# A change to a kernel

A Trainium2 kernel in raw Bass. Each change is traced through the code before it is run; then its result is given, and at the end why.

## The inputs

From the reference program:

~~~python
D_MODEL = 1024
BATCH = 1
SEQ = 256
DEPTH = 1
D_MIX = D_MODEL
D_CONF = D_MIX // 4
D_ATT = D_MIX // 4
D_SC = D_MIX // 4
D_POOL = D_MIX - D_CONF - D_ATT - D_SC
HEAD_DIM = 64
N_ATT_HEADS = D_ATT // HEAD_DIM
CONF_KERNEL = 31
SC_KERNEL = 3
POOL_WINDOWS = (2, 4, 8, 16)
N_POOL_GROUPS = len(POOL_WINDOWS)
POOL_GROUP_DIM = D_POOL // N_POOL_GROUPS
D_FF = 4 * D_MODEL
D_PLE = 256
Q_BLOCK = 128
EPS = 1e-6
SPLITS = (2 * D_CONF, D_ATT, D_ATT, D_ATT, N_ATT_HEADS, D_SC, D_SC, D_SC, D_POOL)
D_IN = sum(SPLITS)
SPLIT_IDX = tuple(int(s) for s in np.cumsum(SPLITS)[:-1])
DEPTH_2 = 2
N_EVEN = (DEPTH_2 + 1) // 2
N_ODD = DEPTH_2 // 2
ROPE_THETA = 10000.0
MLA_HEADS = 8
MLA_Q_LORA = 384
MLA_KV_LORA = 256
MLA_NOPE = 64
MLA_ROPE = 32
MLA_V = 64
DIFF_HEADS = 4
DIFF_HD = 64
DIFF_V = 2 * DIFF_HD
A_IN = MLA_Q_LORA + MLA_KV_LORA + MLA_ROPE + 2 * DIFF_HEADS * 2 * DIFF_HD + DIFF_HEADS * DIFF_V
A_MIX = MLA_HEADS * MLA_V + DIFF_HEADS * DIFF_V
SSM_HEADS = 8
def setup_inputs(seed=0):
    out = dict(first_inputs(seed))
    for name, value in second_inputs(seed + 1).items():
        if name != "x":
            out[name + "_2"] = value
    return out
def setup_inputs(seed=0):
    import zlib
    import numpy as np
    out = dict(_drawn_inputs(seed))
    spreads = {}
    factors = {'b_forget': 8.0,
     'conf_ln_g': 2.872,
     'conf_ln_b': 7.677,
     'pool_scale': 2.773,
     'g_ple_pre': 5.235,
     'a_q_norm_2': 8.0,
     'a_kv_norm_2': 8.0,
     'a_lq1_2': 5.757,
     'a_lk1_2': 200.0,
     'a_subln_2': 9.11,
     's_conv_b_2': 6.762,
     's_d_2': 200.0,
     's_norm_2': 39.65,
     'h_g_norm_2': 72.714,
     'h_lower_bound_2': 8.0,
     'norm_ffn_2': 5.936,
     'a_lq2_2': 5.433,
     'a_lk2_2': 4.901,
     's_dt_bias_2': 8.0,
     's_a_log_2': 8.0}
    for name, (base, spread) in spreads.items():
        noise = np.random.default_rng([zlib.crc32(name.encode()), seed]).standard_normal(out[name].shape)
        drawn = base * np.exp(spread * noise) if base else spread * noise
        out[name] = jnp.asarray(drawn.astype(out[name].dtype))
    for name, factor in factors.items():
        out[name] = (out[name] * factor).astype(out[name].dtype)
    return out
~~~

## The kernel

This version passes the check below. Parts that the changes do not touch are left out, as marked.

~~~python
from contextlib import ExitStack
import numpy as np
import concourse.bass as bass
from concourse import mybir
ALU = mybir.AluOpType
ACT = mybir.ActivationFunctionType
F32 = mybir.dt.float32
F32R = mybir.dt.float32r
BF16 = mybir.dt.bfloat16
I32 = mybir.dt.int32
AX = mybir.AxisListType.X
EPS = 1e-6
# ... lines 13 to 15 left out
NW = 4
SCN = 11136
# ... lines 18 to 58 left out
    def up(self, name, *step):
        s, by = STEPS_OF.get(name, name), 16 if name.startswith("dma") else 1
        n = self.now.get(s, 0) + by
        self.now[s] = n
        assert self.value.setdefault((name, step), n) == n, (name, step)
        return self.semaphore(s), by
    def at(self, name, *step):
        return self.semaphore(STEPS_OF.get(name, name)), self.value[name, step] if self.filled else 1
# ... lines 67 to 74 left out
HALF = (slice(0, 512), slice(512, 1024))
def tokens(tb):
    return slice(128 * tb, 128 * tb + 128)
def program(nc, D, out):
    with ExitStack() as ctx:
        def sb(name, shape, dt=F32):
            return ctx.enter_context(nc.sbuf_tensor(name, shape, dt))
# ... lines 82 to 87 left out
        up, at = tally.up, tally.at
        ps = [ctx.enter_context(nc.psum_tensor(f"ps{i}", [128, 512], F32)) for i in range(8)]
        cst = sb("cst", [128, C_N])
        prm = sb("prm", [128, P_N])
        rows = sb("rows", [128, 2, 1024])
        srow = sb("srow", [128, 264])
        h = sb("h", [128, 2, 1024])
        xf = sb("xf", [128, 8, 256])
        xhl = sb("xhl", [128, 8, 2, 256], F32R)
        xh, xl = (xhl[:, :, i, :] for i in range(2))
        hs = sb("hs", [128, 2, 1024])
# ... lines 99 to 106 stand in the diff
        fh_f, fl_f = (nc.alloc_sbuf_tensor_at(f"fs{i}", [128, 1536], F32, offset=at_f + 6144 * i) for i in range(2))
        f6, l6 = (y[:, :, :].rearrange("p a (k n) -> p (a k) n", k=2) for y in (fh, fl))
        idb = sb("idb", [128, 128], BF16)
        mab = sb("mab", [128, 128], BF16)
        mtb = sb("mtb", [128, 128], BF16)
        st = sb("st", [128, 96])
        at_s = nc.sbuf_base
        SC = sb("SC", [128, SCN])
# ... lines 115 to 119 left out
        class Scratch:
            def __init__(self):
                self.at = 0
            def __call__(self, *dims):
                n = int(np.prod(dims))
                v = SC[:, self.at:self.at + n]
# ... lines 126 to 143 left out
        vs = sc(2, 256)
# ... lines 145 to 147 left out
        pv = sc(2, 256)
# ... lines 149 to 205 left out
        slots = []
# ... lines 207 to 216 left out
        SEG = {"a": 0, "b": 256, "q": 512, "k": 768, "v": 1024, "h": 1284, "sb": 1540, "c": 1796, "p": 2052}
        S = {}
        for n in ("a", "b", "q", "k", "v", "p", "h", "c", "sb"):
            S[n] = cols(w_in, SEG[n], 256)
        S["out"] = {i: krows(D["w_out"], 2 * i, 2) for i in (3, 2, 1, 0)}
        def mlp_slots(n, ups, down):
            got = [[] for _ in range(n)]
            for j in range(n + 3):
                if j < n:
                    got[j] += [cols(w, 256 * j, 256) for w in ups]
# ... lines 227 to 229 left out
        UP, DOWN = {}, {}
# ... lines 231 to 247 left out
        S["hq"] = [cols(sw, 1544 + 256 * i, 256) for i in range(2)]
        S["hg"] = [kcols(sw, 4 * i, 4, 3080, 512) for i in range(2)]
        S["sout"] = {i: krows(D["s_w_out_2"], 2 * i, 2) for i in (0, 1, 2, 3)}
        UP["f1"], DOWN["f1"] = mlp_slots(11, [D["ffn_gate_1"], D["ffn_up_1"]], D["ffn_down_1"])
        def halves_ready(i):
            return at("dve_lo", i)
# ... lines 254 to 262 stand in the diff
        ACC = {1: ((6, 0), (7, 2)), 2: ((6, 0), (3, 1)), 3: ((7, 2), (3, 1)), 4: ((4, 2), (7, 3)), 5: ((7, 1), (0, 2)),
               6: ((5, 2), (7, 1)), 7: ((7, 6), (0, 2))}
        TURN = {0: ((0, 1), (2, 3)), 1: ((4, 5), (6, 0)), 2: ((7, 2), (4, 5)), 3: ((6, 0), (6, 0)), 4: ((1, 0), (4, 2)),
                5: ((6, 5), (6, 5)), 6: ((6, 0), (5, 2))}
        LAST = {1: S["out"][0], 2: DOWN["ff"][15], 3: S["gate"][3], 4: S["aout"][1], 5: DOWN["f0"][10], 6: S["sout"][3],
                7: DOWN["f1"][10]}
        def sums_ready(n, tb, half):
            return at("pe_slot", LAST[n]) if (tb, half) == (1, 1) else at("pe_sums", n, tb, half)
        HEADS = {"ff": 4, "f0": 2, "f1": 2}
        HEAD = {"ff": ((3, 1), (4, 5)), "f0": ((6, 5), (1, 0)), "f1": ((3, 4), (6, 0))}
        RING = {"ff": ((7, 2), (4, 5)), "f0": ((3, 4), (6, 5)), "f1": ((1, 5), (3, 4))}
        NORM = {"ff": 1, "f0": 4, "f1": 6}
        def steps(i):
            if i >= 8:
                return ("logits", "exp", "scale", "turn", "mix")
            return ("logits", "exp", "scale") + (("sub", "turn", "mix", "norm", "back") if i % 2 else ())
# ... lines 279 to 289 left out
        def tensor(e):
            def mm(o, a, b, start, stop):
                return e.matmul(o, a, b, start=start, stop=stop, skip_group_check=True)
# ... lines 293 to 296 left out
            def turn(o, x):
                return e.transpose(o, x, C(C_ID))
            def weight(i):
                return [y.rearrange("p (k n) -> p k n", k=slots[i][1]) for y in (high_of(i), low_of(i))]
            def feat(i, o):
                wH, wL = weight(i)
                kt, nt = slots[i][1], slots[i][2] // 128
                e.wait_ge(*at("act_high", i))
                for t in range(nt):
                    c, y = slice(128 * t, 128 * t + 128), o[:, 256 * t:256 * t + 256]
                    for x in (xh, xl):
                        for k in range(kt):
                            mm(y, wH[:, k, c], x[:, k, :], x is xh and k == 0, False)
                    if t == 0:
                        e.wait_ge(*halves_ready(i))
                    for k in range(kt):
                        d = mm(y, wL[:, k, c], xh[:, k, :], False, k == kt - 1)
                d.then_inc(*up("pe_slot", i))
            def feat_parts(i, banks):
                wH, wL = weight(i)
                kt = slots[i][1]
                e.wait_ge(*at("act_high", i))
                for t in range(2):
                    c = slice(128 * t, 128 * t + 128)
                    for k in range(kt):
                        mm(ps[banks[t]][:, :], wH[:, k, c], xhl[:, k, :, :], k == 0, False)
                    if t == 0:
                        e.wait_ge(*halves_ready(i))
                    for k in range(kt):
                        d = mm(ps[banks[t]][:, 0:256], wL[:, k, c], xh[:, k, :], False, k == kt - 1)
                d.then_inc(*up("pe_slot", i))
            def tok(i, outs, tb, k0=0, first=True, final=True, x=(xh, xl), x_low=None):
                wH, wL = weight(i)
                kt, s = slots[i][1], tokens(tb)
                if tb == 0:
                    e.wait_ge(*at("act_high", i))
                for o, c in outs:
                    for k in range(kt):
                        mm(o, x[0][:, k0 + k, s], wH[:, k, c], first and k == 0, False)
                if x_low:
                    e.wait_ge(*x_low)
                for o, c in outs:
                    for k in range(kt):
                        mm(o, x[1][:, k0 + k, s], wH[:, k, c], False, False)
                if tb == 0:
                    e.wait_ge(*halves_ready(i))
                for o, c in outs:
                    for k in range(kt):
# ... lines 345 to 350 stand in the diff
            def norm_turn(n, tb):
                for c in range(2):
                    e.wait_ge(*(at("act_hs", n, c) if (n, tb) == (0, 1) or (n, tb, c) == (3, 1, 1) else at("dve_hs", n, tb, c)))
                    for k in range(4):
                        d = turn(ps[TURN[n][tb][c]][:, 128 * k:128 * k + 128],
                                 hs[:, tb, 512 * c + 128 * k:512 * c + 128 * k + 128])
                    d.then_inc(*up("pe_turned", n, tb, c))
            def project(n, sl, i, tb, order, x_low=None):
                tok(sl[i], sums(n, tb), tb, 2 * i, i == order[0], False, x_low=x_low)
            def project_half(n, sl, i, tb, half, x_low=None):
                s, c, o = tokens(tb), HALF[half], ps[ACC[n][tb][half]][:, :]
                wH, wL = weight(sl[i])
                if (tb, half) == (0, 0):
                    e.wait_ge(*at("act_high", sl[i]))
                for k in range(2):
                    mm(o, xh[:, 2 * i + k, s], wH[:, k, c], False, False)
                if x_low:
                    e.wait_ge(*x_low)
                for k in range(2):
                    mm(o, xl[:, 2 * i + k, s], wH[:, k, c], False, False)
                if (tb, half) == (0, 0):
                    e.wait_ge(*halves_ready(sl[i]))
                for k in range(2):
                    d = mm(o, xh[:, 2 * i + k, s], wL[:, k, c], False, k == 1)
                d.then_inc(*(up("pe_slot", sl[i]) if (tb, half) == (1, 1) else up("pe_sums", n, tb, half)))
            def project_end(n, sl, tb, half, order, x_low=None):
                s, c, o = tokens(tb), HALF[half], ps[ACC[n][tb][half]][:, :]
                for i in order[2:]:
                    wH, wL = weight(sl[i])
                    if (tb, half) == (0, 0):
                        e.wait_ge(*at("act_high", sl[i]))
                    for x in (xh, xl):
                        if x is xl and i == order[2] and x_low:
                            e.wait_ge(*x_low)
                        for k in range(2):
                            mm(o, x[:, 2 * i + k, s], wH[:, k, c], False, False)
                    if (tb, half) == (0, 0):
                        e.wait_ge(*halves_ready(sl[i]))
                    for k in range(2):
                        d = mm(o, xh[:, 2 * i + k, s], wL[:, k, c], False, i == order[3] and k == 1)
                    if (tb, half) == (1, 1):
                        d.then_inc(*up("pe_slot", sl[i]))
                if (tb, half) != (1, 1):
                    d.then_inc(*up("pe_sums", n, tb, half))
            def logits(o, q_, k_, extra=None):
                for q, (lo, n) in enumerate(((0, 128), (128, 256))):
                    c = slice(128 * q, 128 * q + 128)
# ... lines 398 to 402 left out
            def turn_map(o, p):
                for j in range(3):
                    d = turn(o[:, 128 * j:128 * j + 128], p[:, 128 * j:128 * j + 128])
                return d
            def first_mixer():
# ... lines 408 to 413 left out
                norm_turn(0, 0)
                warm(2)
                norm_turn(0, 1)
                warm(5)
                e.wait_ge(*at("act_xh", 0, 1, 1))
                wH, wL = weight(S["a"])
                for n, (w, x) in enumerate(((wH, xh), (wH, xl), (wL, xh))):
                    for t in range(2):
                        if n == 0:
                            e.wait_ge(*(at("act_high", 0) if t else at("act_first_high")))
                        elif n == 2:
                            e.wait_ge(*(halves_ready(S["a"]) if t else at("dve_first_low")))
                        elif t == 0:
                            e.wait_ge(*at("dve_xl", 0, 1, 1))
                        for k in range(8):
                            d = mm(ps[(4, 2)[t]][:, 0:256], w[:, k, 128 * t:128 * t + 128], x[:, k, :], n == 0 and k == 0,
                                   n == 2 and k == 7)
                d.then_inc(*up("pe_slot", S["a"]))
                feat(S["b"], ps[5])
                e.wait_ge(*at("dma_wf", 1))
                for k in range(8):
                    d = mm(ps[6][0:36, 0:256], wf[:, k, :], xf[:, k, :], k == 0, k == 7)
# ... lines 436 to 446 stand in the diff
                for t in range(2):
                    o = ps[(5, 4)[t]]
                    if t == 1:
                        e.wait_ge(*at("dve_glu", 0))
                    for i in range(2):
                        for tb in range(2):
                            d = mm(o[:, 256 * i:256 * i + 256], pv[:, tb, 128 * t:128 * t + 128], band[:, 2 * t + i, tb, :],
# ... lines 454 to 462 left out
                def forget_mix(i):
                    o, p, c = ps[(1, 3, 5, 1)[i]], PTf[:, i % 3, :], slice(128 * (i // 2), 128 * (i // 2) + 128)
                    e.wait_ge(*at("act_forget_turned", i))
                    mm(o[:, 0:128], vs[:, 0, c], p[:, 0:128], True, True)
                    mm(o[:, 128:256], vs[:, 0, c], p[:, 128:256], True, False)
                    mm(o[:, 128:256], vs[:, 1, c], p[:, 256:384], False, True).then_inc(*up("pe_forget_mixed", i))
# ... lines 469 to 505 left out
                feat(S["sb"], ps[3])
# ... lines 507 to 536 left out
                project(1, sl, 2, 1, order)
                e.wait_ge(*at("dve_mix_low", 1, 1))
                project(1, sl, 1, 1, order)
                e.wait_ge(*at("dve_mix_low", 0, 1))
                norm_turn(1, 0)
                project_half(1, sl, 0, 1, 0)
                project_half(1, sl, 0, 1, 1)
# ... lines 544 to 559 stand in the diff
                    tok(down[j], [(ps[ACC[s_next][tb][c]][:, :], HALF[c]) for c in halves], tb, 0, j == 0, False, x)
                def down_end(tb, half):
                    for j in range(n - 3, n):
                        wH, wL = weight(down[j])
                        if (tb, half) == (0, 0):
                            e.wait_ge(*halves_ready(down[j]))
                            e.wait_ge(*at("dve_hidden_low", l, j))
                        for k in range(2):
                            c = slice(256 * k + 128 * tb, 256 * k + 128 * tb + 128)
                            d = mm3(ps[ACC[s_next][tb][half]][:, :], fh[:, j % 3, c], fl[:, j % 3, c], wH[:, k, HALF[half]],
                                    wL[:, k, HALF[half]], False, j == n - 1 and k == 1)
                        if (tb, half) == (1, 1):
                            d.then_inc(*up("pe_slot", down[j]))
                    if (tb, half) != (1, 1):
                        d.then_inc(*up("pe_sums", s_next, tb, half))
                def down_end_blocks():
                    for j in range(n - 3, n):
                        wH, wL = weight(down[j])
                        if gated and j == n - 2:
                            norm_turn(s_next, 0)
                        for half in range(2):
                            for k in range(2):
                                c = slice(256 * k + 128, 256 * k + 256)
                                d = mm3(ps[ACC[s_next][1][half]][:, :], fh[:, j % 3, c], fl[:, j % 3, c], wH[:, k, HALF[half]],
                                        wL[:, k, HALF[half]], False, j == n - 1 and k == 1)
                            if (j, half) == (n - 1, 0):
                                d.then_inc(*up("pe_sums", s_next, 1, 0))
# ... lines 587 to 608 stand in the diff
                    e.wait_ge(*at("dve_head", l, 1, 0))
                    head_turn(1, 0, 4, 7)
                    down_block(0, 0, (1,))
                    e.wait_ge(*at("dve_head", l, 1, 1))
                    head_turn(1, 4, 2, 2)
                    head_turn(0, 6, 2, 4)
                    head_turn(1, 6, 2, 5)
                    e.wait_ge(*at("dve_head_low", l, 1, 0))
                    down_block(0, 1)
                for j in range(head, n):
                    if gated:
                        if j > head:
# ... lines 621 to 627 stand in the diff
                    else:
                        if j < head + 2:
                            e.wait_ge(*at("dve_head_low", l, *((1, 4), (1, 6))[j - head]))
                        else:
# ... lines 632 to 638 stand in the diff
                            e.wait_ge(*at("dve_hidden_low", l, j - 3))
                        elif gated:
                            e.wait_ge(*at("dve_head_low", l, 1, 0))
                        else:
                            e.wait_ge(*at("dve_head_low", l, 1, 4 if j - 3 < 3 else 6))
                        down_block(j - 3, 0)
                        down_block(j - 3, 1)
                for half in range(2):
                    down_end(0, half)
                if l != "f1":
# ... lines 649 to 652 left out
            def gate():
                bank, order = ((4, 5), (6, 0)), (0, 1, 2, 3)
                e.wait_ge(*at("dve_p_low"))
                d = tok(S["proj"], [(ps[bank[0][c]][:, :], HALF[c]) for c in range(2)], 0, x=phl)
                d.then_inc(*up("pe_proj"))
                norm_turn(2, 0)
                tok(S["proj"], [(ps[bank[1][c]][:, :], HALF[c]) for c in range(2)], 1, x=phl)
                e.wait_ge(*at("act_xh", 2, 0, 1))
                for i in order[:3]:
                    project(3, S["gate"], i, 0, order, at("dve_xl", 2, 0, 1) if i == order[0] else None)
                e.wait_ge(*at("act_embed", 0, 1))
                norm_turn(2, 1)
# ... lines 665 to 667 left out
                for i in order[:3]:
                    project(3, S["gate"], i, 1, order, at("dve_xl", 2, 1, 1) if i == order[0] else None)
                project_half(3, S["gate"], 3, 1, 0)
                e.wait_ge(*at("act_embed", 1, 1))
                norm_turn(3, 0)
                project_half(3, S["gate"], 3, 1, 1)
            def wide(n, names, banks):
                todo = [(name, i) for name in names for i in range(2)]
                e.wait_ge(*at("act_xh", n, 0, 1))
                for tb in range(2):
                    for name, i in todo:
# ... lines 679 to 682 left out
                        d = tok(S[name][i], [(ps[banks[name][tb]][:, :], slice(0, 512))], tb, 4 * i, i == 0, i == 1,
                                x_low=at("dve_xl", n, tb, 1) if (name, i) == todo[0] else None)
# ... lines 685 to 688 left out
            def attention():
# ... lines 690 to 772 left out
                def map_back(i):
# ... lines 774 to 781 left out
                    for tb in range(2):
                        turn(ps[BACK_BANK[i][tb]][:, 0:128], on[:, i // 2 % 2, 128 * tb:128 * tb + 128]).then_inc(
# ... lines 784 to 807 left out
                wH, wL = weight(S["ukv"])
                e.wait_ge(*at("dve_latent_low", 1, 1))
                e.wait_ge(*halves_ready(S["ukv"]))
# ... lines 811 to 819 left out
                d.then_inc(*up("pe_slot", S["ukv"]))
# ... lines 821 to 862 left out
            def recurrent():
# ... lines 864 to 931 left out
                def gated(tb):
# ... lines 933 to 1013 left out
        def scalar(e):
# ... lines 1015 to 1023 left out
            def highs(upto):
                while high[0] <= min(upto, len(slots) - 1):
                    i = high[0]
                    e.wait_ge(*at(f"dma_raw{i % NRAW}", i))
                    if i >= NW:
                        e.wait_ge(*at("pe_slot", i - NW))
                    e.activation(high_of(i), raw_of(i), ACT.Copy).then_inc(*up("act_high", i))
                    high[0] += 1
            def norm_high(n, tb):
                for c in range(2):
                    e.wait_ge(*at("dve_xf", n, tb, c))
                    e.activation(xh[:, 4 * c:4 * c + 4, tokens(tb)], xf[:, 4 * c:4 * c + 4, tokens(tb)], ACT.Copy).then_inc(
                        *up("act_xh", n, tb, c))
            def part_high(t0, t1, tb, step):
                e.activation(xh[:, t0:t1, tokens(tb)], xf[:, t0:t1, tokens(tb)], ACT.Copy).then_inc(*up("act_part_high", *step))
# ... lines 1039 to 1074 left out
            def first_mixer():
# ... lines 1076 to 1083 left out
                for t in range(2):
                    x, y = (z.rearrange("p (k n) -> p k n", k=8)[:, :, 128 * t:128 * t + 128] for z in (raw_of(0), high_of(0)))
                    e.activation(y, x, ACT.Copy).then_inc(*(up("act_high", 0) if t else up("act_first_high")))
# ... lines 1087 to 1090 left out
                for i, (o, c) in enumerate(((idb, C_ID), (mab, C_MA), (mtb, C_MT))):
                    e.activation(o[:, :], C(c), ACT.Copy).then_inc(*up("act_masks", i))
                e.wait_ge(*at("pe_slot", S["b"]))
# ... lines 1094 to 1099 left out
                R = slice(0, 36)
# ... lines 1101 to 1105 left out
                e.wait_ge(*at("pe_slot", S["q"]))
                for i in range(2):
                    r = slice(64 * i, 64 * i + 64)
                    e.activation(qm.rearrange("p (t i) n -> p t i n", i=2)[r, :, i, :],
                                 ps[7][r, :].rearrange("p (t n) -> p t n", t=2), ACT.Copy, scale=0.125).then_inc(*up("act_q", i))
                taps(10, 12)
                e.wait_ge(*at("pe_slot", S["k"]))
# ... lines 1113 to 1122 stand in the diff
                e.activation(hsb, ps[3][:, :], ACT.Copy).then_inc(*up("act_short_h"))
                highs(9)
                taps(17, 19)
                for t in range(2):
                    e.wait_ge(*at("pe_band", t))
                    for i in range(2):
                        r = slice(64 * i, 64 * i + 64)
                        e.activation(dT[r, t, :], ps[(5, 4)[t]][r, 256 * i:256 * i + 256], ACT.Copy).then_inc(
# ... lines 1131 to 1137 left out
                def forget_turned(i):
# ... lines 1139 to 1141 left out
                    e.activation(PTf[:, i % 3, :], ps[(4, 5, 5, 4)[i]][:, 0:384], ACT.Copy).then_inc(*up("act_forget_turned", i))
                def forget_out(i):
                    r = slice(64 * (i % 2), 64 * (i % 2) + 64)
                    e.wait_ge(*at("pe_forget_mixed", i))
                    e.activation(xf[r, 2 + i // 2, :], ps[(1, 3, 5, 1)[i]][r, 0:256], ACT.Copy).then_inc(
# ... lines 1147 to 1173 left out
                e.wait_ge(*at("pe_slot", S["sb"]))
# ... lines 1175 to 1191 left out
                for t in range(2):
                    e.activation(csq[:, t, :], cacc[:, t, :], ACT.Silu, scale=P("ln_g", t), bias=P("ln_b", t)).then_inc(
# ... lines 1194 to 1200 left out
                e.activation(xf[:, 0:2, :], ps[3][:, :].rearrange("p (t n) -> p t n", t=2), ACT.Copy).then_inc(
# ... lines 1202 to 1210 left out
                highs(UP["ff"][2][0])
                post_squares(1, 1)
                highs(UP["ff"][3][0])
                norm_squares(1, 1)
            def ffn(l):
                ups, down, n, gated = UP[l], DOWN[l], len(DOWN[l]), l != "ff"
# ... lines 1217 to 1225 stand in the diff
                                 ACT.Copy).then_inc(*up("act_head_high", l, tb, t0))
                norm_high(s, 1)
                head_block(0)
                if gated:
                    highs(ups[0][1] + 3)
                    head_turned(0, 0, 4, 7)
                    highs(ups[1][1] + 3)
                else:
                    head_turned(0, 0, 4, 7)
                    head_turned(0, 4, 2, 2)
                    highs(ups[3][0] + 3)
                head_block(1)
                if gated:
                    highs(ups[2][1] + 3)
                    head_turned(1, 0, 4, 2)
                else:
# ... lines 1242 to 1244 left out
                    e.wait_ge(*at("pe_slot", down[0]))
                    head_turned(0, 6, 2, 4)
                    head_turned(1, 6, 2, 5)
                for j in range(head, n):
                    if j > head or not gated:
                        highs((down[j - 3] if j >= 3 else ups[j][-1]) + 3)
                    e.wait_ge(*at("dve_sum", l, j, 0, 1))
                    if j >= head + 2:
                        e.wait_ge(*at("dve_hidden", l, j - 2))
                    e.activation(rb[:, j % 2, :], (gsum if gated else usum)[:, j % 2, :],
                                 ACT.Silu if gated else ACT.Relu).then_inc(*up("act_hidden", l, j))
                    e.wait_ge(*at("dve_hidden", l, j))
                    if j >= 3:
                        e.wait_ge(*at("pe_slot", down[j - 3]))
                    e.activation(fh[:, j % 3, :], fb[:, j % 2, :], ACT.Copy).then_inc(*up("act_hidden_high", l, j))
                    if l == "ff" and j == n - 4:
                        e.wait_ge(*at("dma_pT"))
                        e.activation(phl[0][:, :, :], pT, ACT.Copy).then_inc(*up("act_p_high"))
                highs(down[n - 1] + 1)
            def gate():
                def embed(tb):
                    e.wait_ge(*(at("pe_slot", S["proj"]) if tb else at("pe_proj")))
                    for c in range(2):
                        e.activation(e0[:, tb, HALF[c]], ps[((4, 5), (6, 0))[tb][c]][:, :], ACT.Copy).then_inc(
# ... lines 1269 to 1296 left out
            def attention():
# ... lines 1298 to 1300 left out
                for j in range(2):
                    for tb in range(2):
                        s, v = tokens(tb), ps[((3, 7), (1, 2))[j][tb]][:, :].rearrange("p (k n) -> p k n", k=4)
                        e.wait_ge(*at("pe_roped", j, tb))
                        if j == 0:
                            for i in range(2):
                                r = slice(64 * i, 64 * i + 64)
                                e.activation(dqm.rearrange("p (k i) n -> p k i n", i=2)[r, :, i, s], v[r], ACT.Copy).then_inc(
                                    *up("act_dq", tb, i))
                        else:
                            e.activation(dkT[:, :, s], v, ACT.Copy).then_inc(*up("act_dk", tb))
# ... lines 1312 to 1314 left out
                e.wait_ge(*at("pe_slot", S["lat"][3]))
                for tb in range(2):
                    for c in range(2):
                        e.activation(lat[:, tb, 336 * c:336 * c + 336], ps[((4, 5), (6, 0))[tb][c]][:, 0:336], ACT.Copy).then_inc(
# ... lines 1319 to 1332 left out
                def map_turned(i):
# ... lines 1334 to 1342 left out
                    e.activation(o, ps[TURN_BANK[i]][:, 0:384], ACT.Copy).then_inc(*up("act_map_turned", i))
                def map_out(i):
# ... lines 1345 to 1352 left out
                    else:
                        r = slice(64 * (i % 2), 64 * (i % 2) + 64)
                        e.activation(xf[r, (i - 8) // 2, :], o[r, 0:256], ACT.Copy).then_inc(*up("act_latent_out", i))
# ... lines 1356 to 1362 left out
                e.wait_ge(*at("pe_slot", S["dv"][0]))
# ... lines 1364 to 1367 left out
                e.wait_ge(*at("pe_slot", S["dv"][1]))
                for tb in range(2):
                    e.activation(dvs[:, tb, :], ps[(3, 1)[tb]][:, :], ACT.Copy).then_inc(*up("act_dv", tb))
# ... lines 1371 to 1376 left out
                for i in range(2):
                    e.wait_ge(*at("pe_slot", S["uq"][i]))
                    e.wait_ge(*at("pe_latent_turned", 1, 1))
                    e.wait_ge(*at("dve_rope_read", "k", 1))
                    for tb in range(2):
                        v = ps[((7, 5), (6, 3))[tb][i]][:, 0:384].rearrange("p (a b) -> p a b", a=4)
                        o = qf[:, tb, 384 * i:384 * i + 384].rearrange("p (a b) -> p a b", a=4)
                        e.activation(o[:, :, 0:64], v[:, :, 0:64], ACT.Copy).then_inc(*up("act_q_latent", i, tb))
# ... lines 1385 to 1387 left out
                e.wait_ge(*at("pe_slot", S["ukv"]))
                for tb in range(2):
                    kv = kf[:, tb, :].rearrange("p (a b) -> p a b", a=8)
                    e.activation(kv[:, :, 0:64], ps[(7, 6)[tb]][:, :].rearrange("p (a b) -> p a b", a=8), ACT.Copy).then_inc(
                        *up("act_k_latent", tb))
                    e.activation(vm[:, tb, :], ps[(4, 5)[tb]][:, :], ACT.Copy).then_inc(*up("act_v_latent", tb))
                tick(6, do)
                for c in range(2):
                    for j, o in enumerate((qT, kT2)):
                        for tb in range(2):
                            e.wait_ge(*at("pe_qk_turned", j, tb, c))
                            e.activation(o[0:96, 4 * c:4 * c + 4, tokens(tb)],
                                         ps[((0, 7), (4, 6))[tb][j]][0:96, :].rearrange("p (k n) -> p k n", k=4),
                                         ACT.Copy).then_inc(*up("act_qk_turned", j, tb, c))
# ... lines 1402 to 1432 left out
            def between():
# ... lines 1434 to 1439 left out
            def recurrent():
# ... lines 1441 to 1444 left out
                def z_silu(tb):
                    e.wait_ge(*(at("pe_slot", S["z"][1]) if tb else at("pe_wide", "z")))
                    e.activation(sz[:, tb, :], ps[(3, 4)[tb]][:, :], ACT.Silu).then_inc(*up("act_z", tb))
                def hi_copy(tb):
                    e.wait_ge(*(at("pe_slot", S["hi"][1]) if tb else at("pe_wide", "hi")))
                    e.activation(hiv[:, tb, :], ps[(7, 1)[tb]][:, :], ACT.Copy).then_inc(*up("act_hi", tb))
# ... lines 1451 to 1460 left out
                for i in range(2):
                    v = ps[3 + i][:, :].rearrange("p (t n) -> p t n", t=2)
                    e.wait_ge(*at("pe_slot", S["hf"][i]))
# ... lines 1464 to 1468 left out
                def conv_silu(i):
                    for t in (2 * i, 2 * i + 1):
                        e.wait_ge(*at("dve_conv", t))
                        e.activation(xb[:, t, :], xb[:, t, :], ACT.Silu, bias=P("cb", t)).then_inc(*up("act_xb", t))
                for i in range(4):
                    e.wait_ge(*at("pe_slot", S["xbc"][i]))
                    e.activation(xf[:, 2 * i:2 * i + 2, :], ps[XBC_BANK[i]][:, :].rearrange("p (t n) -> p t n", t=2),
                                 ACT.Copy).then_inc(*up("act_xbc", i))
# ... lines 1477 to 1480 left out
                def queries(i):
                    e.wait_ge(*at("pe_slot", S["hq"][i]))
                    e.activation(hq[:, 2 * i:2 * i + 2, :], ps[(6, 0)[i]][:, :].rearrange("p (t n) -> p t n", t=2),
                                 ACT.Silu).then_inc(*up("act_hq", i))
# ... lines 1485 to 1503 left out
                e.activation(ST2, ps[7][:, :].rearrange("p (h n) -> p h n", h=4), ACT.Copy).then_inc(*up("act_between"))
# ... lines 1505 to 1520 left out
                for tb in range(2):
                    e.wait_ge(*(at("pe_slot", S["hg"][1]) if tb else at("pe_hg")))
                    e.activation(shg[:, tb, :], ps[(2, 5)[tb]][:, :], ACT.Silu).then_inc(*up("act_silu", tb))
# ... lines 1524 to 1557 left out
        def vector(e):
            low = [0]
            def lows(upto):
                while low[0] <= min(upto, len(slots) - 1):
                    i = low[0]
                    e.wait_ge(*at("act_high", i))
                    e.tensor_tensor(low_of(i), raw_of(i), high_of(i).bitcast(F32), ALU.subtract).then_inc(*up("dve_lo", i))
                    low[0] += 1
            def low_half(i, half):
# ... lines 1567 to 1569 left out
                if half == 0:
                    e.wait_ge(*at("act_high", i))
# ... lines 1572 to 1600 left out
            def norm_columns_low(n, tb):
                for c in range(2):
                    e.wait_ge(*at("act_xh", n, tb, c))
                    low_part(4 * c, 4 * c + 4, tb).then_inc(*up("dve_xl", n, tb, c))
# ... lines 1605 to 1648 left out
            def first_mixer():
# ... lines 1650 to 1665 left out
                for t in range(2):
                    x, y, z = (z.rearrange("p (k n) -> p k n", k=8)[:, :, 128 * t:128 * t + 128]
                               for z in (raw_of(0), high_of(0), low_of(0)))
                    e.wait_ge(*(at("act_high", 0) if t else at("act_first_high")))
# ... lines 1670 to 1716 left out
                def mix_low(i):
                    t0 = {3: 6, 2: 4, 0: 0, 1: 2}[i]
                    for tb in range(2):
                        e.wait_ge(*at("act_part_high", 1, i, tb))
                        low_part(t0, t0 + 2, tb).then_inc(*up("dve_mix_low", i, tb))
# ... lines 1722 to 1734 left out
                e.wait_ge(*at("pe_slot", S["c"]))
# ... lines 1736 to 1749 left out
                e.wait_ge(*at("pe_slot", S["sb"]))
# ... lines 1751 to 1777 left out
                lows(UP["ff"][2][0])
                norm_rows(1, 1)
                lows(UP["ff"][3][0])
            def ffn(l):
                ups, down, n, gated = UP[l], DOWN[l], len(DOWN[l]), l != "ff"
                head, s = HEADS[l], NORM[l]
# ... lines 1784 to 1792 stand in the diff
                            e.scalar_tensor_tensor(SC[:, f + 512 * k:f + 512 * k + 512], ps[HEAD[l][tb][k]][:, :], 0.0,
                                                   SC[:, r + 512 * k:r + 512 * k + 512], ALU.max, ALU.mult).then_inc(
                                *up("dve_head", l, tb, k))
                def head_turned(tb, t0, m, b):
                    s = tokens(tb)
                    e.wait_ge(*at("act_head_high", l, tb, t0))
                    e.tensor_tensor(l6[:, t0 % 6:t0 % 6 + m, s], ps[b][:, 0:128 * m].rearrange("p (k n) -> p k n", k=m),
                                    f6[:, t0 % 6:t0 % 6 + m, s].bitcast(F32), ALU.subtract).then_inc(
                        *up("dve_head_low", l, tb, t0))
                def add_parts(j, which, x, banks):
                    e.wait_ge(*at("pe_slot", ups[j][which]))
# ... lines 1804 to 1807 left out
                head_block(0)
                if gated:
                    lows(ups[0][1] + 3)
                    head_turned(0, 0, 4, 7)
                    lows(ups[1][1] + 3)
                    head_block(1)
                    lows(ups[2][1] + 2)
                    add_parts(head, 0, gsum, RING[l][0])
                    lows(ups[2][1] + 3)
                    head_turned(1, 0, 4, 2)
                    add_parts(head, 1, usum, RING[l][1])
                else:
                    head_turned(0, 0, 4, 7)
                    head_turned(0, 4, 2, 2)
                    lows(ups[3][0] + 2)
                    head_block(1)
                    lows(ups[3][0] + 3)
# ... lines 1825 to 1829 left out
                for j in range(head, n):
# ... lines 1831 to 1879 left out
            def attention():
# ... lines 1881 to 1898 left out
                for tb in range(2):
                    for j, n in enumerate(("dq", "dk")):
                        e.wait_ge(*(at("pe_slot", S[n][1]) if tb else at("pe_wide", n)))
# ... lines 1902 to 2014 left out
                def mix_low(i):
                    t0 = (0, 2, 4, 6)[i]
                    for tb in range(2):
                        e.wait_ge(*at("act_part_high", 4, i, tb))
                        low_part(t0, t0 + 2, tb).then_inc(*up("dve_mix2_low", i, tb))
# ... lines 2020 to 2045 left out
            def between():
# ... lines 2047 to 2057 left out
            def recurrent():
# ... lines 2059 to 2183 left out
                def gated_mean(tb):
# ... lines 2185 to 2188 left out
                    e.tensor_scalar(st[:, 28 + 4 * tb:32 + 4 * tb], st[:, 20 + 4 * tb:24 + 4 * tb], 1.0 / 128, EPS, ALU.mult,
                                    ALU.add).then_inc(*up("dve_mean", "gated", tb))
                def gated_out(tb):
                    e.wait_ge(*at("pool_rstd", "gated", tb))
# ... lines 2193 to 2280 left out
        def gpsimd(e):
# ... lines 2282 to 2298 left out
            e.wait_ge(*at("act_high", 3))
# ... lines 2300 to 2365 left out
        def sync(e):
            for tb in range(2):
                e.dma_start(h[:, tb, :], D["x"][tokens(tb), :]).then_inc(*up(f"dma_h{tb}"))
            e.dma_start(prm[:, :], D["prm"]).then_inc(*up("dma_prm"))
            e.dma_start(cst[:, 0:128], D["cst"][:, 0:128]).then_inc(*up("dma_ident"))
            for i, (src, kt, n) in enumerate(slots):
                if i >= NRAW:
                    e.wait_ge(*halves_ready(i - NRAW))
                e.dma_start(raw_of(i).rearrange("p (k n) -> p k n", k=kt), src).then_inc(*up(f"dma_raw{i % NRAW}", i))
            for tb in range(2):
                for c in range(2):
                    e.wait_ge(*(at("act_out", tb) if c else at("dve_out", tb)))
                    e.dma_start(out[tokens(tb), HALF[c]], hs[:, tb, HALF[c]]).then_inc(*up("dma_out", tb, c))
# ... lines 2379 to 2409 left out
    for dim, at in ((32, 0), (64, 32)):
        inv = (f(1) / np.power(f(10000.0), np.arange(0, dim, 2, dtype=f) / f(dim))).astype(f)
        ang = (pos[:, None] * inv[None, :]).astype(f)
        for tb in range(2):
# ... lines 2414 to 2477 left out
~~~

## The check

Each version is built for the chip and then run in the instruction-level simulator with its race detector on. The run must end, and the outputs must be finite and agree with the reference within bounds. A version can fail by a data race, a semaphore race, a deadlock, NaN or inf, wrong values, a read of memory that it has not written, or a refusal by the build. The simulator fills memory that was never written with NaN and refuses most reads of bytes that still belong to an earlier tile. The race detector takes semaphore waits and drains, with what follows from them, as order. Queue order serves between TensorE's matmuls and transposes, except in the row-tile case below; on another engine it does not order a compute instruction's write after an earlier compute instruction's read, whatever the distance. It also counts as data races, when nothing orders them, two engines on one PSUM bank and 32-partition quadrant, reads included; two matmuls from different row tiles of one tiling mode into one bank and quadrant; and two Pool instructions in which different Q7 cores both read or both write the same 16 partitions, the cores being counted from each operand's start partition. A wait on an engine's compute instruction covers its earlier compute instructions. Most reads of SBUF or PSUM bytes last written under another tensor's name are refused, padding included.

## Change 1, to the kernel above

~~~diff
--- before.py
+++ after.py
@@ -99,8 +99,7 @@
         hsf = hs[:, :, :].rearrange("p a b -> p (a b)")
         junk = sb("junk", [128, 1024])
         raw = [sb(f"raw{i}", [128, 2048]) for i in range(NRAW)]
-        wh = [sb(f"wh{i}", [128, 2048], F32R) for i in range(NW)]
-        wl = [sb(f"wl{i}", [128, 2048], F32R) for i in range(NW)]
+        wh, wl = (sb(n, [128, NW, 2048], F32R) for n in ("wh", "wl"))
         at_f = nc.sbuf_base
         fh = sb("fh", [128, 3, 512], F32R)
         fl = sb("fl", [128, 3, 512], F32R)
@@ -254,9 +253,14 @@
         def raw_of(i):
             return raw[i % NRAW][:, 0:slots[i][1] * slots[i][2]]
         def high_of(i):
-            return wh[i % NW][:, 0:slots[i][1] * slots[i][2]]
+            return wh[:, i % NW, 0:slots[i][1] * slots[i][2]]
         def low_of(i):
-            return wl[i % NW][:, 0:slots[i][1] * slots[i][2]]
+            return wl[:, i % NW, 0:slots[i][1] * slots[i][2]]
+        def turned_pair(i):
+            return i % NW == NW - 1
+        def place(i, j):
+            k = (j - i) ^ turned_pair(i)
+            return slice(256 * k, 256 * k + 256)
         GAIN = [P(n, 0, 8) for n in ("g_mix_pre", "g_mlp_pre", "g_ple_pre", "nm0", "nf0", "nm1", "nf1")]
         ROW = {1: rows[:, 0, :], 2: rows[:, 1, :], 3: rows[:, 0, :]}
         ROW_READY = {1: ("dma_row0", 0), 2: ("dma_row1", 0), 3: ("dma_row0", 1)}
@@ -345,6 +349,42 @@
                         d = mm(o, x[0][:, k0 + k, s], wL[:, k, c], False, final and k == kt - 1)
                 if tb == 1:
                     d.then_inc(*up("pe_slot", i))
+                return d
+            def tok_pair(i, bank, tb, early=False, x_low=None, between=(None, None)):
+                p, o, s = i % NW, ps[bank], tokens(tb)
+                wH, wL = ((y[:, 0::NW - 1, :] if turned_pair(i) else y[:, p:p + 2, :]).rearrange("p a (k n) -> p k a n", k=8)
+                          for y in (wh, wl))
+                both = o[:, :].rearrange("p (a n) -> p a n", a=2)
+                if tb == 0:
+                    e.wait_ge(*at("act_high", i))
+                if early:
+                    for j in (i, i + 1):
+                        if j > i:
+                            e.wait_ge(*at("act_high", j))
+                        for k in range(8):
+                            mm(o[:, place(i, j)], xh[:, k, s], weight(j)[0][:, k, :], j == i and k == 0, False)
+                else:
+                    if tb == 0:
+                        e.wait_ge(*at("act_high", i + 1))
+                    for k in range(8):
+                        mm(both, xh[:, k, s], wH[:, k, :, :], k == 0, False)
+                if between[0]:
+                    between[0]()
+                if x_low:
+                    e.wait_ge(*x_low)
+                for k in range(8):
+                    mm(both, xl[:, k, s], wH[:, k, :, :], False, False)
+                if between[1]:
+                    between[1]()
+                if tb == 0:
+                    e.wait_ge(*halves_ready(i))
+                    e.wait_ge(*halves_ready(i + 1))
+                for k in range(8 - tb):
+                    d = mm(both, xh[:, k, s], wL[:, k, :, :], False, k == 7)
+                if tb == 1:
+                    for j in (i, i + 1):
+                        d = mm(o[:, place(i, j)], xh[:, 7, s], weight(j)[1][:, 7, :], False, True)
+                        d.then_inc(*up("pe_slot", j))
                 return d
             def sums(n, tb):
                 return [(ps[ACC[n][tb][c]][:, :], HALF[c]) for c in range(2)]
@@ -436,11 +476,9 @@
                 d.then_inc(*up("pe_forget"))
                 feat(S["q"], ps[7])
                 feat(S["k"], ps[0])
-                for tb in range(2):
-                    tok(S["v"], [(ps[1][:, 256 * tb:256 * tb + 256], slice(0, 256))], tb)
+                tok_pair(S["v"], 1, 0)
                 e.wait_ge(*at("dve_glu", 1))
-                for tb in range(2):
-                    tok(S["p"], [(ps[2][:, 256 * tb:256 * tb + 256], slice(0, 256))], tb)
+                tok_pair(S["v"], 2, 1)
                 feat(S["h"], ps[3])
                 e.wait_ge(*at("dma_band"))
                 e.wait_ge(*at("act_pool_v"))
@@ -544,16 +582,20 @@
             def ffn(l):
                 ups, down, n, gated = UP[l], DOWN[l], len(DOWN[l]), l != "ff"
                 head, s = HEADS[l], NORM[l]
-                def head_block(tb, j, k):
-                    b, c = (HEAD[l][tb][k], j) if gated else (HEAD[l][tb][j // 2], j % 2)
-                    d = tok(ups[j][k], [(ps[b][:, 256 * c:256 * c + 256], slice(0, 256))], tb,
-                            x_low=at("dve_xl", s, tb, 1) if (j, k) == (0, 0) else None)
-                    if tb == 0 and (j, k) == (head - 1, len(ups[j]) - 1):
+                def head_pair(tb, c):
+                    turning = lambda: norm_turn(s, 1)
+                    d = tok_pair(ups[c][0] if gated else ups[2 * c][0], HEAD[l][tb][c], tb, (tb, c) == (0, 0),
+                                 at("dve_xl", s, tb, 1) if c == 0 else None,
+                                 ((turning, None) if l == "f1" else (None, turning)) if (tb, c) == (0, 1) else (None, None))
+                    if (tb, c) == (0, 1):
                         d.then_inc(*up("pe_head", l))
                 def head_turn(tb, t0, m, b):
-                    f = SC[:, 9088 + 1024 * tb:9088 + 1024 * tb + 256 * head]
                     for k in range(m):
-                        d = turn(ps[b][:, 128 * k:128 * k + 128], f[:, 128 * (t0 + k):128 * (t0 + k) + 128])
+                        j, f = (t0 + k) // 2, 9088 + 1024 * tb + 128 * (t0 + k)
+                        if not gated:
+                            i = ups[j - j % 2][0]
+                            f = 9088 + 1024 * tb + 512 * (j // 2) + place(i, ups[j][0]).start + 128 * ((t0 + k) % 2)
+                        d = turn(ps[b][:, 128 * k:128 * k + 128], SC[:, f:f + 128])
                     d.then_inc(*up("pe_head_turned", l, tb, t0))
                 def down_block(j, tb, halves=(0, 1)):
                     x = [y[:, j % 3, :].rearrange("p (k n) -> p k n", k=2) for y in (fh, fl)]
@@ -587,22 +629,15 @@
                         d.then_inc(*up("pe_slot", down[j]))
                 s_next = s + 1
                 e.wait_ge(*at("act_xh", s, 0, 1))
-                for j in range(head):
-                    for k in range(len(ups[j])):
-                        if (j, k) == (head - 1, len(ups[j]) - 1):
-                            norm_turn(s, 1)
-                        head_block(0, j, k)
+                head_pair(0, 0)
+                head_pair(0, 1)
                 e.wait_ge(*at("act_xh", s, 1, 1))
-                for j in range(head):
-                    for k in range(len(ups[j])):
-                        head_block(1, j, k)
-                    if j == 0 and gated:
-                        e.wait_ge(*at("dve_head", l, 0, 0))
-                        head_turn(0, 0, 4, 7)
-                    elif j == 0:
-                        e.wait_ge(*at("dve_head", l, 0, 1))
-                        head_turn(0, 0, 4, 7)
-                        head_turn(0, 4, 2, 2)
+                head_pair(1, 0)
+                e.wait_ge(*at("dve_head", l, 0, 1))
+                head_turn(0, 0, 4, 7)
+                if not gated:
+                    head_turn(0, 4, 2, 2)
+                head_pair(1, 1)
                 if not gated:
                     e.wait_ge(*at("dve_head_low", l, 0, 4))
                     down_block(0, 0, (0,))
@@ -621,7 +656,7 @@
                             e.wait_ge(*at("dve_sum", l, j - 1, 0, 1))
                         feat_parts(ups[j][0], RING[l][0])
                         if j == head:
-                            e.wait_ge(*at("dve_head", l, 0, 0))
+                            e.wait_ge(*at("dve_head", l, 0, 1))
                         else:
                             e.wait_ge(*at("dve_sum", l, j - 1, 1, 1))
                         feat_parts(ups[j][1], RING[l][1])
@@ -632,7 +667,7 @@
                             e.wait_ge(*at("dve_sum", l, j - 2, 0, 1))
                         feat_parts(ups[j][0], RING[l][(j - head) % 2])
                     if gated and j == head:
-                        e.wait_ge(*at("dve_head", l, 1, 0))
+                        e.wait_ge(*at("dve_head", l, 1, 1))
                         head_turn(1, 0, 4, 2)
                     if j >= 3:
                         if j - 3 >= head:
@@ -1113,10 +1148,14 @@
                 e.activation(kT, ps[0][:, :].rearrange("p (t n) -> p t n", t=2), ACT.Copy).then_inc(*up("act_k"))
                 highs(7)
                 e.wait_ge(*at("pe_slot", S["v"]))
-                e.activation(vs, ps[1][:, :].rearrange("p (t n) -> p t n", t=2), ACT.Copy).then_inc(*up("act_v"))
+                for tb in range(2):
+                    d = e.activation(vs[:, tb, :], ps[1 + tb][:, place(S["v"], S["v"])], ACT.Copy)
+                d.then_inc(*up("act_v"))
                 taps(12, 14)
                 e.wait_ge(*at("pe_slot", S["p"]))
-                e.activation(pv, ps[2][:, :].rearrange("p (t n) -> p t n", t=2), ACT.Copy).then_inc(*up("act_pool_v"))
+                for tb in range(2):
+                    d = e.activation(pv[:, tb, :], ps[1 + tb][:, place(S["v"], S["p"])], ACT.Copy)
+                d.then_inc(*up("act_pool_v"))
                 highs(8)
                 taps(14, 17)
                 e.wait_ge(*at("pe_slot", S["h"]))
@@ -1217,9 +1256,12 @@
                 head, s = HEADS[l], NORM[l]
                 def head_block(tb):
                     e.wait_ge(*(at("pe_slot", ups[head - 1][-1]) if tb else at("pe_head", l)))
-                    for k in range(1 if gated else 2):
-                        e.activation(SC[:, 7040 + 1024 * tb + 512 * k:7040 + 1024 * tb + 512 * k + 512],
-                                     ps[HEAD[l][tb][k]][:, :], ACT.Silu if gated else ACT.Relu).then_inc(*up("act_head", l, tb, k))
+                    for c in range(2):
+                        n, x = 512, ps[HEAD[l][tb][c]][:, :]
+                        if gated:
+                            n, x = 256, x[:, place(ups[c][0], ups[c][0])]
+                        r = 7040 + 1024 * tb + n * c
+                        e.activation(SC[:, r:r + n], x, ACT.Silu if gated else ACT.Relu).then_inc(*up("act_head", l, tb, c))
                 def head_turned(tb, t0, m, b):
                     e.wait_ge(*at("pe_head_turned", l, tb, t0))
                     e.activation(f6[:, t0 % 6:t0 % 6 + m, tokens(tb)], ps[b][:, 0:128 * m].rearrange("p (k n) -> p k n", k=m),
@@ -1784,9 +1826,11 @@
                 def head_block(tb):
                     f, r = 9088 + 1024 * tb, 7040 + 1024 * tb
                     if gated:
-                        e.wait_ge(*at("act_head", l, tb, 0))
-                        e.tensor_tensor(SC[:, f:f + 512], ps[HEAD[l][tb][1]][:, :], SC[:, r:r + 512], ALU.mult).then_inc(
-                            *up("dve_head", l, tb, 0))
+                        for c in range(2):
+                            e.wait_ge(*at("act_head", l, tb, c))
+                            e.tensor_tensor(SC[:, f + 256 * c:f + 256 * c + 256],
+                                            ps[HEAD[l][tb][c]][:, place(ups[c][0], ups[c][1])],
+                                            SC[:, r + 256 * c:r + 256 * c + 256], ALU.mult).then_inc(*up("dve_head", l, tb, c))
                     else:
                         for k in range(2):
                             e.wait_ge(*at("act_head", l, tb, k))
~~~

### Trace

1. Hunks in order.
- `wh`, `wl` become single `[128, NW, 2048]` F32R tensors of the same total size.
- `high_of`/`low_of` index them; `turned_pair` and `place` are new.
- `tok_pair` is new: two adjacent slots feed one PSUM bank and increment `pe_slot` for both.
- First mixer: v and p form one pair, `ps[1]` for tb 0 and `ps[2]` for tb 1.
- PE `ffn`: `head_pair`, permuted `head_turn` source, new head order, and two gated waits moved to `dve_head` step 1.
- ACT: `vs`/`pv` copies read both banks; `head_block` loops over c.
- DVE: gated `head_block` becomes two 256-column multiplies.

2. Operands of `tok_pair`. The moving operand is `wH[:, k, :, :]`, shape [128, 2, 256], and `both` is [128, 2, 256], one bank of 512 fp32. For `i % NW == 3`, `y[:, 0::3, :]` takes planes 0 and 3 with step 6144 elements, inside the row and under the 32768 limit. Plane 0 holds slot i+1, so slot i lands in columns 256:512. `place(i, i)` gives `0 ^ True` = 1, columns 256:512, and `place(i, i+1)` gives 0:256. These agree. Each paired slot is `cols(.., 256)`, and `range(8)` over xh gives 8×256 = 2048, a full plane, written by `highs`/`lows` under the names `wh`/`wl`. The operands are legal and written.

3. Slot numbers. In order a, b, q, k, v, p: v=4, p=5, unturned, planes 0 and 1. Then h=6, c=7, sb=8, out=9..12, and ff ups start at 13 provided nothing else is interposed: pairs (13,14) and (15,16), the second turned. In `mlp_slots` the printed lines put only ups at j=0..2, consistent with `down[j - 3]`, so ff ups 0..3 and gated g0,u0,g1,u1 are consecutive.

4. Accumulation bits. In `early`, only `j == i and k == 0` starts, which clears the bank. The first matmul of slot i+1 then finds its bits clear and overwrites, as the Trainium skill's "PSUM — Partial Sum Buffer" states for disjoint columns. For tb=1, `range(7)` plus the two k=7 matmuls complete the low pass. Each column receives 24 terms.

5. v/p banks: does ACT meet TensorE in `ps[1]` or `ps[2]`? `pe_slot` v rides on the k=7 matmul into `ps[2][:, 0:256]`. The next matmul writes `ps[2][:, 256:512]` and carries `pe_slot` p. ACT runs `e.wait_ge(*at("pe_slot", S["v"]))`, then tb=0 copies `ps[1][:, 0:256]`, which is complete because matmuls finish in order. Then tb=1 runs `e.activation(vs[:, tb, :], ps[1 + tb][:, place(S["v"], S["v"])], ACT.Copy)`, reading `ps[2][:, 0:256]` on all 128 partitions. The wait covers the v matmul and earlier ones, not the p matmul after it. The wait on `pe_slot` p comes later, after `taps(12, 14)`. `highs(7)` before it waits only on `pe_slot` up to slot 3 (`i - NW`). The tb=0 copy delays the read in time but is neither a wait nor a drain. Before the change v owned `ps[1]` and p owned `ps[2]`, so the question did not arise. Now a ScalarE read and a TensorE write share bank 2 in every quadrant with no order between them. The same PSUM page says disjoint columns of one bank and quadrant still collide, and the check counts this as a data race.

6. Can the run stall before that point? `tok_pair(S["v"], 1, 0)` needs `act_high` 4, 5 and `dve_lo` 4, 5. `highs` for slot 5 needs `pe_slot` 1 (b), already passed. ACT reaches `highs(7)` at the latest after `pe_slot` k (slot 3), without `pe_slot` v. DVE's `lows` calls in the first mixer are left out. `dve_glu` 1, which PE already awaited before p, depends, of the projections, on a and b only. The printed lines show no cycle.

7. Later reuse of `ps[1]`. The p copy now reads `ps[1][:, 256:512]`, and `forget_mix(0)` writes `ps[1]`. PE runs `e.wait_ge(*at("act_pool_v"))` before the band matmuls, and that increment sits on the last of the two copies, which covers the earlier one. The reads are ordered before the overwrite.

8. Heads, ff. ACT's `head_block(1)` waits on `pe_slot` of `ups[3][-1]`, the final matmul of `head_pair(1, 1)`, and `head_block(0)` on `pe_head`, the last matmul of pair (0,1). Both follow all writes to the banks read. For tb 0 the banks are 3 and 1, and for tb 1 they are 4 and 5, as before. DVE squares whole banks, so the SC layout follows the bank. `head_turn` for t0+k=4: j=2, i=15, `place(15,15).start`=256, f = 9088+512+256 = 9856, which is slot 15's first half. For t0+k=6: j=3, `place(15,16).start`=0, f=9600, slot 16. The permutation is undone correctly.

9. Ring progress in ff. `head_pair(0,1)` needs highs and lows of 15 and 16. ACT has `highs(UP["ff"][3][0])` and DVE `lows(UP["ff"][3][0])` before `ffn`, and slot 16 needs `pe_slot` 12, the last out slot. `norm_turn(s, 1)` now sits inside the pair and writes TURN[1][1] = banks 6, 0, not bank 1. `head_turn(0, 0, 4, 7)` and `head_turn(0, 4, 2, 2)` come before `head_pair(1,1)`. ACT's `highs(ups[3][0] + 3)` = 19 needs `pe_slot` 15 from that pair, which waits on nothing further. Progress holds.

10. Heads, gated. The bank `HEAD[l][tb][c]` now holds gate c and up c. ACT reads the gate half and increments `act_head` (l, tb, c). DVE waits on that same step before reading the up half of that bank, while ACT moves to the other bank. PE overwrites ring banks later. For f0, `RING` is (3,4), (6,5), and the wait `dve_head` (l,0,1) precedes `feat_parts` into 6, 5. For f1, `RING[0]` = (1,5) and `RING[1]` = (3,4) = `HEAD["f1"][0]`, under the same wait. `head_turn(1, 0, 4, 2)` now waits for (l,1,1), both halves. For f1, `norm_turn(6,1)` writes banks 5, 2, and for f0 banks 4, 2, none of which is an open head bank. ACT's `highs(ups[1][1] + 3)` needs `pe_slot` g1 from `head_pair(1,1)`, which follows `head_turn(0,0,4,7)`, in line with ACT's order. Nothing further arises here.

11. Weighing. The operands look buildable, values are consistent, and no cycle shows. The one fault is in step 5: the `vs` copy from `ps[2]` is ordered only after the `pe_slot` v matmul, while the `pe_slot` p matmul writes the same bank next. No semaphore orders the two on any schedule, and this is in the first mixer, before the head code. The forecast is a data race on PSUM bank 2.

Verdict before the run: it fails with a data race (chance of passing: 6 in 100).

### Result

The version failed with a data race.

~~~text
PsumBankConflict: PSUM bank conflict (core 0): Activation READ(ps2) and the earlier PE WRITE(ps2) both use PSUM bank 2, partitions 0-31, and nothing orders them: the earlier instruction is PE instruction #278 and engine Activation is only synchronized with PE instructions through #277.
Prior Instruction I-671 :  PE Matmult out=[dt.float32@ps2_set+256:[[512, 128], [1, 256]]] in=[dt.float32r@wl_set+3840:[[8192, 128], [1, 256]], dt.float32r@xhl_set+3712:[[4096, 128], [1, 128]]] start_tensor_calc=False stop_tensor_calc=True tile_size=(128, 128) tile_position=(0, 0)  update:S[pe_slot]++1
Current Instruction I-6124 : ACT Activation out=[dt.float32@SC_set+7004:[[11136, 128], [1, 256]]] in=[dt.float32@ps2_set:[[512, 128], [1, 256]], 0, 1, 0] func=ActivationFunctionType.Copy  update:S[act_first]++1
~~~

## Trying a fix

Step 5 found this: PE #278 is the p matmul (`wl_set+3840`, `ps2_set+256`), Activation I-6124 the second `vs` copy from `ps2_set`, synchronized through #277, the v matmul. A repair can wait for `pe_slot` of `S["p"]` before that copy; the heads already wait for whole banks.

~~~diff
--- before.py
+++ after.py
@@ -1148,5 +1148,5 @@
                 e.activation(kT, ps[0][:, :].rearrange("p (t n) -> p t n", t=2), ACT.Copy).then_inc(*up("act_k"))
                 highs(7)
-                e.wait_ge(*at("pe_slot", S["v"]))
+                e.wait_ge(*at("pe_slot", S["p"]))
                 for tb in range(2):
                     d = e.activation(vs[:, tb, :], ps[1 + tb][:, place(S["v"], S["v"])], ACT.Copy)
~~~

The `vs` copies now follow the last matmul into `ps[2]`, so PE #278 is counted. That matmul comes directly after the v matmul, with no TensorE wait between them, so the later wait adds no cycle. The `pv` copies keep their wait, and `act_pool_v` still guards reuse of both banks. What remains is a second fault hidden by the first, most likely in the heads, whose surroundings are partly left out. Chance of passing: 90 in 100.

The patched version passed the check.

The run confirms that the one changed wait removes the conflict and that no second fault shows in the simulator; the patched version was not run on a chip. The patch cures the fault and keeps the pairing. It gives up a little: the copy of `ps[1][:, 0:256]` now also waits for slot p's last matmul, which writes only `ps[2]`, and the later wait on `S["p"]` becomes redundant. A wait for `pe_slot` of `S["p"]` was one repair and not the only one: a TensorE wait on `act_v` between the last v matmul and the last p matmul would order the same two accesses the other way round.

## Why change 1 failed

The deciding rule stands in the Trainium skill's "PSUM — Partial Sum Buffer": two engines need an order per bank and quadrant, even on disjoint columns. Before the change, v and p had separate banks, so each copy's own `pe_slot` wait sufficed. On a chip, by that page, an overlap raises `PSUM_COLLISION` and can corrupt the read; whether the two overlap in time was not run.

The trace in hindsight. Step 5 decided it and named the reported pair. Step 1 undercounts: it lists two gated waits moved to `dve_head` step 1, but the diff moves three, the third being the wait before `head_turn(0, 0, 4, 7)`. This did not bear on the verdict. Several claims rested on left-out lines, among them ff ups starting at 13 (step 3, used in steps 8 and 9), the paired up slots being consecutive (step 3; the lines of `mlp_slots` that place the down slots are not printed), and in step 6 the DVE `lows` calls, ACT reaching `highs(7)` without `pe_slot` v, and `dve_glu` 1 depending, of the projections, on a and b only. The first run reached the conflict, which settles step 6's doubt about a stall. The patched version passed, so in the simulator the code of steps 7 to 10 hid no second fault.

To carry over. When a change packs two results into one PSUM bank, check that every ScalarE or VectorE access to that bank is ordered, before or after, against every matmul that writes the bank in the same quadrant, not just against the one that finishes its own columns. Accesses by ScalarE and VectorE to one bank and quadrant need an order between each other too, reads included.
